# Transformer layer: forgetting and sliding-window attention, then top-4 mixture of experts

A Trainium2 kernel in raw Bass, and a series of changes to it. Each change is traced through the code, then its result is given.

The kernel runs one program per engine inside a single block, and semaphores alone order the engines. ScalarE and VectorE normalize each 128-row tile of `x`, TensorE transposes and projects it into PSUM banks, and eight forgetting heads and eight windowed heads are scored, softmaxed and mixed tile by tile. A bank is handed on and handed back through counts such as `t_full`, `t_free`, `a_full`, `va_ready`, `vb_ready` and `zf_ready`. After the router has placed tokens into slots of 128, Pool gathers rows for each of the 32 experts, TensorE multiplies them with weight chunks held in `ring`, and ScalarE and VectorE apply the clamped gate. Pool then adds each result to `out` with an accumulating indirect DMA, one expert after another.

## The inputs

The reference program's inputs, by name, type and shape:

~~~text
x: float32 [1, 512, 1024]
norm_mix: float32 [1, 1024]
w_in: float32 [1, 1024, 2312]
b_forget: float32 [1, 8]
q_norm_fox: float32 [1, 64]
k_norm_fox: float32 [1, 64]
q_norm_swa: float32 [1, 64]
k_norm_swa: float32 [1, 64]
sinks: float32 [1, 8]
rel_bias: float32 [32, 8]
w_out: float32 [1, 1024, 1024]
norm_moe: float32 [1, 1024]
w_router: float32 [1, 1024, 32]
b_router: float32 [1, 32]
w_up_gate: float32 [1, 32, 1024, 2048]
b_up_gate: float32 [1, 32, 2048]
w_down: float32 [1, 32, 1024, 1024]
b_down: float32 [1, 32, 1024]
~~~

## The kernel

This version passes the check below. Parts that the changes do not touch are left out, as marked.

~~~python
from contextlib import ExitStack
import numpy as np
import concourse.bass as bass
from concourse import mybir
F32 = mybir.dt.float32
BF16 = mybir.dt.bfloat16
U32 = mybir.dt.uint32
I32 = mybir.dt.int32
ALU = mybir.AluOpType
ACT = mybir.ActivationFunctionType
AX = mybir.AxisListType
P = 128
SEQ = 512
D = 1024
TILES = SEQ // P
KT = D // P
HD = 64
HEADS = 8
KV = 2
GROUP = HEADS // KV
BUCKETS = 32
WINDOW = 128
MAX_DISTANCE = 128
EXPERTS = 32
TOPK = 4
LIMIT = 7.0
ALPHA = 1.702
EPS = 1e-6
NEG = -1e30
BAND = 2 * WINDOW
TOEP = 3 * WINDOW
HALF = 512
HW = HEADS * HD
IN_WIDTH = 4 * HW + HEADS + 2 * KV * HD
OUT_ROWS = SEQ + P
OVER = TOPK * SEQ // P - 1
CHUNKS = 12
CHUNK_COLS = 2 * D
QA, KA, VA, FG, QB, KB = 0, HW, 2 * HW, 3 * HW, 3 * HW + HEADS, 4 * HW + HEADS
CH = ["kvf", "ka", "va", "qa", "qb"]
CH_AT = {"ka": KA, "va": VA, "qa": QA, "qb": QB}
KVF = 2 * KV * HD + HEADS
NORMED = ["kvf", "ka", "qa", "qb"]
def later(t):
    return not (isinstance(t, int) and t == 0)
def bucket_table():
# ... lines 47 to 97 left out
def layer_kernel(nc, x, norm_mix, w_in, b_forget, q_norm_fox, k_norm_fox, q_norm_swa, k_norm_swa, sinks,
# ... lines 99 to 101 left out
    T, A = bank_plan(order)
    toep_dram = nc.dram_tensor("toeplitz_rows", [P, HEADS * TOEP], F32, kind="Internal").ap()
    hn2_dram = nc.dram_tensor("normed_rows", [SEQ, D], F32, kind="Internal").ap()
    ctx = ExitStack()
    with ctx:
        def sb(name, shape, dt=F32, at=ctx):
            return at.enter_context(nc.sbuf_tensor(name, shape, dt))
        def sem(name):
            return ctx.enter_context(nc.semaphore(name))
# ... lines 111 to 230 left out
        banks = [ctx.enter_context(nc.psum_tensor(f"bank{i}", [P, HALF], F32)) for i in range(8)]
# ... lines 232 to 311 left out
        def t_filled(eng, key, half=0):
            b, n = T[(key, half)]
            eng.wait_ge(t_full[b], n + 1)
            return b
        def t_evacuated(eng, key, half=0):
            b, n = T[(key, half)]
            eng.wait_ge(t_free[b], n + 1)
        def head_of(i):
            h = i % HEADS
            return i < HEADS, h, h // 2, HD * (h % 2)
        def keys_of(g):
            t, fox = g // 16, g % 16 < HEADS
            first = 0 if fox or t == 0 else t - 1
            return first, t + 1 - first
        block = ctx.enter_context(nc.Block())
        @block.sync
        def _(sp):
            def load_small(dst, src):
                sp.dma_start(dst, src, allow_slow_non_contiguous=True).then_inc(small_loaded, 16)
            def load_x(t):
                if t >= 2:
                    t_filled(sp, ("hn", t - 2), 1)
                sp.dma_start(xt[:, t % 2, :], x[0, t * P:(t + 1) * P, :]).then_inc(x_loaded[t % 2], 16)
            def load_win(n):
                c = CH[n]
                if n >= 2:
                    b, k = A[(("proj", CH[n - 2], TILES - 1), 0)]
                    sp.wait_ge(a_full[b], k + 1)
                dst = w_buf[n % 2]
                if c == "kvf":
                    sp.dma_start(dst[:, :, 0:2 * KV * HD], w_in[0, :, KB:IN_WIDTH].rearrange("(k p) n -> p k n", p=P)
                                 ).then_inc(win_loaded[0], 16)
                    sp.dma_start(dst[:, :, 2 * KV * HD:KVF], w_in[0, :, FG:QB].rearrange("(k p) n -> p k n", p=P)
                                 ).then_inc(win_loaded[0], 16)
                else:
                    sp.dma_start(dst, w_in[0, :, CH_AT[c]:CH_AT[c] + HW].rearrange("(k p) n -> p k n", p=P)
                                 ).then_inc(win_loaded[n % 2], 16)
# ... lines 349 to 351 left out
            for j, g in enumerate((q_norm_fox, k_norm_fox, q_norm_swa, k_norm_swa)):
                for half in range(2):
                    load_small(gcols[half * HD:(half + 1) * HD, j:j + 1], g.rearrange("a d -> d a"))
            load_small(bf_b[:, :], b_forget.broadcast_to([P, HEADS]))
            load_small(sink_b[:, :], sinks.broadcast_to([P, HEADS]))
            load_small(br_b[:, :], b_router.broadcast_to([P, EXPERTS]))
            load_small(wr[:, :, :], w_router[0].rearrange("(k p) n -> p k n", p=P))
            load_small(rel[0:BUCKETS, :], rel_bias)
            load_small(tabs, buckets)
            load_win(0)
            load_x(2)
            load_x(3)
            load_win(1)
            sp.wait_ge(t_free[T[(("toep", HEADS - 2), 0)][0]], T[(("toep", HEADS - 2), 0)][1] + 1)
            sp.wait_ge(t_free[T[(("toep", HEADS - 1), 0)][0]], T[(("toep", HEADS - 1), 0)][1] + 1)
# ... lines 367 to 371 left out
            for h in range(HEADS):
                sp.dma_start(swa_bias[:, h, :], skew[:, h * TOEP:h * TOEP + BAND]).then_inc(bias_loaded, 16)
            def load_chunk(c, e):
                dst = ring[:, c * CHUNK_COLS:(c + 1) * CHUNK_COLS].rearrange("p (k n) -> p k n", k=2)
                k = c % 4
                if c < 8:
                    src = w_up_gate[0, e, k * 2 * P:(k + 1) * 2 * P, (c // 4) * D:(c // 4 + 1) * D]
                else:
                    src = w_down[0, e, k * 2 * P:(k + 1) * 2 * P, :]
                return dst, src.rearrange("(k p) n -> p k n", p=P)
# ... lines 382 to 423 left out
        def _(pool):
            g = nc.gpsimd
            for dst, v in ((ident, 0.0), (ident_b, 0.0), (ones, 1.0), (ones_b, 1.0), (tri, 1.0), (before, 1.0),
                           (causal, 0.0), (expert_row, 0.0)):
                g.memset(dst[:, :], v).then_inc(consts, 1)
            g.memset(head_row[:, :, :], 0.0).then_inc(consts, 1)
            g.iota(iota_slot[:, :], pattern=[[1, SEQ]], base=0, channel_multiplier=0,
                   allow_small_or_imprecise_dtypes=True).then_inc(consts, 1)
            g.iota(iota_exp[:, :], pattern=[[1, EXPERTS]], base=0, channel_multiplier=0,
                   allow_small_or_imprecise_dtypes=True).then_inc(consts, 1)
            g.iota(lane[:, :], pattern=[[0, 1]], base=0, channel_multiplier=1,
                   allow_small_or_imprecise_dtypes=True).then_inc(consts, 1)
            g.iota(slot_trash[:, :], pattern=[[0, 1]], base=SEQ, channel_multiplier=1,
                   allow_small_or_imprecise_dtypes=True).then_inc(consts, 1)
            pool.wait_ge(consts, 13)
            for m in (ident, ident_b):
                g.affine_select(out=m[:, :], in_=m[:, :], compare_op=ALU.not_equal, fill=1.0, base=0,
                                pattern=[[-1, P]], channel_multiplier=1).then_inc(masks_built, 1)
            g.affine_select(out=tri[:, :], in_=tri[:, :], compare_op=ALU.is_ge, fill=0.0, base=0,
                            pattern=[[1, P]], channel_multiplier=-1).then_inc(masks_built, 1)
            g.affine_select(out=before[:, :], in_=before[:, :], compare_op=ALU.is_ge, fill=0.0, base=-1,
# ... lines 445 to 458 left out
            g.memset(ones_f[:, :], 1.0).then_inc(late_consts, 1)
            g.tensor_copy(iota_blk[:, :], iota_slot[:, 0:P]).then_inc(late_consts, 1)
            for j in range(TILES):
                g.memset(idx_rhs[:, j, 0:1], float(P * j - 1024)).then_inc(late_consts, 1)
                g.tensor_copy(idx_rhs[:, j, 1:2], lane[:, :]).then_inc(late_consts, 1)
            pool.wait_ge(late_consts, 3 + 2 * TILES)
            def value(n):
                return n if isinstance(n, int) else pool.to_reg(n)
            def columns(s, e):
                if later(s):
                    pool.wait_ge(idx_psum, s)
                g.tensor_copy(poscol[:, :].unsqueeze(2), posm[:, :, bass.ds(e, 1)]).then_inc(cols_copied, 1)
                g.tensor_copy(idx_rhs[:, :, 2:5].unsqueeze(2), gate_parts[:, :, bass.ds(e, 1), :]
                              ).then_inc(cols_copied, 1)
                copied = value(2 * s + 2)
                pool.wait_ge(consts, 13)
                pool.wait_ge(cols_copied, copied)
                for j in range(TILES):
                    last = g.tensor_scalar(slot_oh[:, j, :], iota_blk[:, :], poscol[:, j:j + 1], None, ALU.is_equal)
                    last.then_inc(onehot_ready, 1)
            def gather(s):
                pool.wait_ge(consts, 13)
                pool.wait_ge(idx_ready, s * 2 + 2)
                if later(s):
                    pool.wait_ge(x_transposed, s)
                pool.indirect_dma_start(
                    out=gx[:, :], out_offset=None, in_=hn2_dram,
                    in_offset=bass.IndirectOffsetOnAxis(ap=gidx[:, 0:1], axis=0),
                    bounds_check=SEQ - 1, oob_is_err=False).then_inc(gathered, 16)
            def select_bias(t, e):
                if later(t):
                    pool.wait_ge(y_psum, t)
                g.tensor_copy(bias_sel[:, :], expert_row[:, bass.ds(e, 1)].broadcast_to([96, P])
                              ).then_inc(sel_ready, 1)
            def scatter(t):
                results, current, before_it = value(t + 1), value(2 * t + 2), value(t * 16)
                pool.wait_ge(consts, 13)
                pool.wait_ge(y_ready, results)
                pool.wait_ge(cur_ready, current)
                if later(t):
                    pool.wait_ge(scattered, before_it)
                pool.indirect_dma_start(
                    out=out, out_offset=bass.IndirectOffsetOnAxis(ap=sidx[:, 0:1], axis=0),
                    in_=y_sb[:, :], in_offset=None, compute_op=ALU.add).then_inc(scattered, 16)
            columns(0, 0)
            pool.wait_ge(rows_stored, 16 * (2 * TILES + 1))
            gather(0)
# ... lines 506 to 515 left out
            scatter(EXPERTS - 1)
            pool.wait_ge(scattered, 16 * EXPERTS)
            pool.wait_ge(over_ready, 1)
            with pool.Fori(0, OVER) as j:
                used = pool.value_load(over_tab[0:1, bass.ds(j + 32, 1)], min_val=0, max_val=1)
                with pool.If(used > 0):
# ... lines 522 to 530 left out
                    scatter(t)
                    pool.wait_ge(scattered, t * 16 + 16)
        @block.scalar
        def _(act):
            a = nc.scalar
            def root(dst, src, eps):
                a.activation(dst, src, ACT.Sqrt, bias=eps).then_inc(rs_ready, 1)
            act.wait_ge(eps_ready, 2)
            def hn(t):
                act.wait_ge(x_loaded[t % 2], 16 * (t // 2 + 1))
                a.activation(s_sb[:, :, :].rearrange("p a n -> p (a n)"), xt[:, t % 2, :], ACT.Square,
                             accum_out=ssx[:, t:t + 1]).then_inc(xn_sq, 1)
                act.wait_ge(xn_sq, t + 1)
                root(rsx[:, t:t + 1], ssx[:, t:t + 1], eps_d[:, :])
            def proj(c, t):
                unit = CH.index(c) * TILES + t
                b, k = A[(("proj", c, t), 0)]
                act.wait_ge(a_full[b], k + 1)
                if c == "va":
                    a.copy(va[:, t, :], acc_ps[b][:, :]).then_inc(va_ready, 1)
                    return
                n = NORMED.index(c) * TILES + t
                w = HW if c != "kvf" else KV * HD
                if n:
                    act.wait_ge(sq_free, n)
                a.activation(sq[:, 0:w], acc_ps[b][:, 0:w], ACT.Square).then_inc(sq_ready, 1)
                heads = HEADS if c != "kvf" else KV
                act.wait_ge(sq_free, n + 1)
                root(rs[:, 0:heads], ss[:, 0:heads], eps_h[:, :])
            def turn(c, t):
                b = t_filled(act, ("turn", c, t))
                cols = slice(t * P, (t + 1) * P)
                dst, j, m = {"qa": (qaT, 0, 4), "ka": (kaT, 1, 4), "qb": (qbT, 2, 4), "kvf": (kbT, 3, 2)}[c]
                act.wait_ge(gcols_ready, 2)
                a.activation(dst[:, :, cols], t_ps[b][:, 0:m * P].rearrange("p (m n) -> p m n", m=m), ACT.Copy,
                             scale=gcols[:, j:j + 1]).then_inc(t_free[b], 1)
            def decay():
                act.wait_ge(f_ready, 1)
                a.activation(ze[:, :, :], za[:, :, :], ACT.Exp, scale=-1.0).then_inc(f_log, 1)
                act.wait_ge(f_log, 1)
                a.activation(ze[:, :, :], ze[:, :, :], ACT.Ln, bias=1.0).then_inc(f_log, 1)
# ... lines 572 to 581 left out
            def probs(g):
                if g % 2 == 0:
                    return
                _, n = keys_of(g)
                b = t_filled(act, ("probs", g))
                if g >= 2:
                    act.wait_ge(value_done, g - 1)
                a.copy(pT[:, g % 2, 0:n * P], t_ps[b][:, 0:n * P]).then_inc(t_free[b], 1)
            def value(g):
                t, i = divmod(g, 16)
                if i == 15:
                    act.wait_ge(sink_in, t + 1)
                    a.activation(sk[:, 1, :], sk[:, 0, :], ACT.Exp).then_inc(sink_exp, 1)
            def mix(t):
                b = t_filled(act, ("mix", t), 1)
                a.copy(mixT[:, 4:8, :], t_ps[b][:, :].rearrange("p (m n) -> p m n", m=4)).then_inc(t_free[b], 1)
            def out1(t):
                act.wait_ge(h_ready, 2 * t + 2)
                if t:
                    act.wait_ge(rows_stored, 32 * t)
                    t_filled(act, ("hn2", t - 1), 1)
                a.activation(hn2[:, :], hb[:, :], ACT.Square, accum_out=ss2[:, 0:1]).then_inc(h_sq, 1)
                act.wait_ge(h_sq, t + 1)
                root(ss2[:, 1:2], ss2[:, 0:1], eps_d[:, :])
            def hn2_(t):
                b = t_filled(act, ("hn2", t), 1)
                a.copy(hn2T[:, 4:8, :], t_ps[b][:, :].rearrange("p (m n) -> p m n", m=4)).then_inc(t_free[b], 1)
            def route(t):
                act.wait_ge(ntop_ready, t + 1)
                a.activation(ex[:, :], top[:, 0:TOPK], ACT.Exp, bias=ntop[:, :], accum_out=exs[:, 0:1]
                             ).then_inc(ex_ready, 1)
# ... lines 613 to 617 left out
            def rows_in(s):
                act.wait_ge(x_transposed, s + 1)
                for half in range(2):
                    a.copy(xT[:, 4 * half:4 * half + 4, :], y_ps[half][:, :].rearrange("p (m n) -> p m n", m=4)
                           ).then_inc(xT_ready, 1)
            def expert(t, ahead):
                act.wait_ge(gmin_ready, t + 1)
                if later(t):
                    act.wait_ge(gs_ready, t)
                a.activation(sig[:, :], gmin[:, :], ACT.Sigmoid, scale=ALPHA).then_inc(sig_ready, 1)
                if ahead:
                    rows_in(t + 1)
                act.wait_ge(act_transposed, t * 2 + 1)
                if later(t):
                    act.wait_ge(y_psum, t)
                a.copy(actT[:, 0:4, :], turn_ps[0][:, :].rearrange("p (m n) -> p m n", m=4)
                       ).then_inc(actT0_ready, 1)
                act.wait_ge(y_psum, t + 1)
                act.wait_ge(cur_ready, t * 2 + 2)
                if later(t):
                    act.wait_ge(scattered, t * 16)
                for half in range(2):
                    last = a.activation(y_sb[:, half * HALF:(half + 1) * HALF], y_ps[half][:, :], ACT.Copy,
                                        scale=gate[:, 0:1])
                last.then_inc(y_ready, 1)
            rows_in(0)
            expert(0, True)
            with act.Fori(1, EXPERTS - 1) as t:
                expert(t, True)
# ... lines 647 to 654 left out
        def _(dve):
            v = nc.vector
            steps = [0]
            def link(ins):
                ins.then_inc(step, 1)
                steps[0] += 1
                dve.wait_ge(step, steps[0])
            v.memset(eps_d[:, :], D * EPS).then_inc(eps_ready, 1)
            v.memset(eps_h[:, :], HD * EPS).then_inc(eps_ready, 1)
            def hn(t):
                dve.wait_ge(rs_ready, t + 1)
                link(v.reciprocal(rsx[:, t:t + 1], rsx[:, t:t + 1]))
                v.tensor_scalar(xt[:, t % 2, :], xt[:, t % 2, :], rsx[:, t:t + 1], None, ALU.mult).then_inc(xn_ready, 1)
                if t == 0:
                    dve.wait_ge(small_loaded, 16 * 15)
                    link(v.tensor_scalar(gmix[:, :], gmix[:, :], D ** 0.5, None, ALU.mult))
                for half in range(2):
                    b = t_filled(dve, ("hn", t), half)
                    v.tensor_tensor(hnT[:, 4 * half:4 * half + 4, t * P:(t + 1) * P],
                                    t_ps[b][:, :].rearrange("p (m n) -> p m n", m=4),
                                    gmix[:, 4 * half:4 * half + 4].unsqueeze(2).broadcast_to([P, 4, P]),
                                    ALU.mult).then_inc(t_free[b], 1)
                if t == 0:
                    for j in (1, 3):
                        v.tensor_scalar(gcols[:, j:j + 1], gcols[:, j:j + 1], HD ** 0.5, None, ALU.mult
                                        ).then_inc(gcols_ready, 1)
                    v.tensor_scalar(nsink[:, :], sink_b[:, :], -1.0, None, ALU.mult).then_inc(step, 1)
                    steps[0] += 1
                    dve.wait_ge(consts, 13)
                    link(v.memset(rel[BUCKETS:BUCKETS + 1, :], 1.0))
                    v.tensor_copy(lams, rel[:, :].unsqueeze(2).broadcast_to([BUCKETS + 1, HEADS, P])
                                  ).then_inc(lams_ready, 1)
            def toep(h):
                b = t_filled(dve, ("toep", h))
                v.tensor_copy(toep_sb[:, h * TOEP:(h + 1) * TOEP], t_ps[b][:, 0:TOEP]).then_inc(t_free[b], 1)
            def proj(c, t):
                if c == "va":
                    return
                b, k = A[(("proj", c, t), 0)]
                n = NORMED.index(c) * TILES + t
                hn_ = HEADS if c != "kvf" else KV
                w = hn_ * HD
                dve.wait_ge(sq_ready, n + 1)
                v.tensor_reduce(ss[:, 0:hn_], sq[:, 0:w].rearrange("p (h d) -> p h d", d=HD), AX.X, ALU.add
                                ).then_inc(sq_free, 1)
                dve.wait_ge(rs_ready, TILES + n + 1)
                link(v.reciprocal(rs[:, 0:hn_], rs[:, 0:hn_]))
                if n >= 2:
                    c2, t2 = NORMED[(n - 2) // TILES], (n - 2) % TILES
                    t_filled(dve, ("turn", c2, t2))
                src = acc_ps[b][:, 0:w].rearrange("p (h d) -> p h d", d=HD)
                r = rs[:, 0:hn_].unsqueeze(2).broadcast_to([P, hn_, HD])
                if c == "kvf":
                    dst = qn[:, n % 2, 0:2 * w].rearrange("p (h u d) -> p u h d", u=2, d=HD)
                    v.tensor_tensor(dst[:, 0, :, :], src, r, ALU.mult).then_inc(qn_ready, 1)
                    v.tensor_tensor(dst[:, 1, :, :], src, r, ALU.mult).then_inc(qn_ready, 1)
                    v.tensor_copy(vb[:, t, :], acc_ps[b][:, KV * HD:2 * KV * HD]).then_inc(vb_ready, 1)
                    v.tensor_tensor(zf[:, t, :], acc_ps[b][:, 2 * KV * HD:KVF], bf_b[:, :], ALU.add
                                    ).then_inc(zf_ready, 1)
                    if t == TILES - 1:
                        dve.wait_ge(zf_ready, TILES)
                        link(v.tensor_scalar(za[:, :, :], zf[:, :, :], -1.0, None, ALU.mult))
                        v.tensor_tensor(za[:, :, :], za[:, :, :], zf[:, :, :], ALU.max).then_inc(f_ready, 1)
                else:
                    v.tensor_tensor(qn[:, n % 2, :].rearrange("p (h d) -> p h d", d=HD), src, r, ALU.mult
                                    ).then_inc(qn_ready, 1)
            def decay():
# ... lines 722 to 733 left out
            def decay_turn():
                b = t_filled(dve, ("decay_turn",))
                src = t_ps[b][0:24, 0:SEQ // 2].bitcast(BF16)
                v.tensor_copy(cT[:, :], src).then_inc(ct_ready, 1)
                v.tensor_scalar(ncT[:, :], src, -1.0, None, ALU.mult).then_inc(t_free[b], 1)
# ... lines 739 to 755 left out
            def probs(g):
                if g % 2:
                    return
                _, n = keys_of(g)
                b = t_filled(dve, ("probs", g))
                if g >= 2:
                    dve.wait_ge(value_done, g - 1)
                v.tensor_copy(pT[:, g % 2, 0:n * P], t_ps[b][:, 0:n * P]).then_inc(t_free[b], 1)
            def value(g):
                t, i = divmod(g, 16)
                if i == 13:
                    dve.wait_ge(score_ready, 16 * t + 16)
                    if t:
                        dve.wait_ge(sink_exp, t)
                    v.tensor_tensor(sk[:, 0, :], sink_b[:, :], negm[:, t % 2, HEADS:], ALU.add).then_inc(sink_in, 1)
                if i == HEADS - 1 or i == 2 * HEADS - 1:
                    fox = i < HEADS
                    lo = 0 if fox else HEADS
                    dve.wait_ge(value_done, g + 1)
                    dve.wait_ge(probs_ready, g + 1)
                    d = den[:, t % 2, lo:lo + HEADS]
                    if not fox:
                        dve.wait_ge(sink_exp, t + 1)
                        link(v.tensor_tensor(d, d, sk[:, 1, :], ALU.add))
                    link(v.reciprocal(rden[:, lo:lo + HEADS], d))
                    if t:
                        t_filled(dve, ("mix", t - 1), 1)
                    elif fox:
                        t_filled(dve, ("turn", "qb", TILES - 1))
                    v.tensor_tensor(o_sb[:, lo * HD:(lo + HEADS) * HD].rearrange("p (h d) -> p h d", d=HD),
                                    o_ps[0 if fox else 1][:, :].rearrange("p (h d) -> p h d", d=HD),
                                    rden[:, lo:lo + HEADS].unsqueeze(2).broadcast_to([P, HEADS, HD]),
                                    ALU.mult).then_inc(mix_ready, 1)
            def mix(t):
                b = t_filled(dve, ("mix", t), 0)
                v.tensor_copy(mixT[:, 0:4, :], t_ps[b][:, :].rearrange("p (m n) -> p m n", m=4)).then_inc(t_free[b], 1)
            def residual(n, t):
                b, k = A[((f"out{n}", t), 0)]
                dve.wait_ge(a_full[b], k + 1)
                dve.wait_ge(h_in, 16 * (t + 1))
                half = hb[:, n * HALF:(n + 1) * HALF]
                v.tensor_tensor(half, acc_ps[b][:, :], half, ALU.add).then_inc(h_ready, 1)
                if n == 1:
                    if t == 0:
# ... lines 800 to 805 left out
            def hn2_(t):
                b = t_filled(dve, ("hn2", t), 0)
                v.tensor_copy(hn2T[:, 0:4, :], t_ps[b][:, :].rearrange("p (m n) -> p m n", m=4)).then_inc(t_free[b], 1)
            def route(t):
                b = t_filled(dve, ("route", t))
                v.tensor_tensor(lg[:, :], t_ps[b][:, 0:EXPERTS], br_b[:, :], ALU.add).then_inc(t_free[b], 1)
                dve.wait_ge(t_free[b], T[(("route", t), 0)][1] + 1)
                link(v.max(top[:, :], lg[:, :]))
# ... lines 814 to 831 left out
            def place():
                b = t_filled(dve, ("place",))
                link(v.scalar_tensor_tensor(
                    out=posm[:, :, :], in0=t_ps[b][:, 0:TILES * EXPERTS].rearrange("p (t e) -> p t e", e=EXPERTS),
                    scalar=1.0, in1=mask[:, :, :], op0=ALU.add, op1=ALU.mult))
                link(v.tensor_scalar(posm[:, :, :], posm[:, :, :], -1.0, None, ALU.add))
                dve.wait_ge(rows_stored, 16 * (2 * TILES + 1))
                dve.wait_ge(ex_ready, TILES)
                v.tensor_copy(ocnt[:, :], t_ps[b][0:EXPERTS, 128:129]).then_inc(placed, 1)
            does = {"hn": hn, "toep": toep, "proj": proj, "decay": decay, "decay_turn": decay_turn,
                    "score": score, "probs": probs, "value": value, "mix": mix,
# ... lines 843 to 847 left out
            def indices(s):
                dve.wait_ge(idx_psum, s + 1)
                if later(s):
                    dve.wait_ge(cur_ready, s * 2)
                v.tensor_reduce(tokf[:, :], gate_ps[0][:, 0:2], AX.X, ALU.add).then_inc(idx_sum, 1)
                v.tensor_reduce(gate_next[:, :], gate_ps[0][:, 2:5], AX.X, ALU.add).then_inc(idx_sum, 1)
# ... lines 854 to 858 left out
                v.tensor_scalar(gidx[:, :], tokf[:, :], 1024.0, None, ALU.add).then_inc(idx_ready, 1)
            def current(t):
                dve.wait_ge(idx_ready, t * 2 + 2)
                if later(t):
                    dve.wait_ge(y_ready, t)
                    dve.wait_ge(scattered, t * 16)
                v.tensor_copy(gate[:, :], gate_next[:, :]).then_inc(cur_ready, 1)
                v.tensor_copy(sidx[:, :], sidx_next[:, :]).then_inc(cur_ready, 1)
            def swiglu_gate(t):
                dve.wait_ge(gate_psum, t + 1)
                if later(t):
                    dve.wait_ge(sig_ready, t)
                for half in range(2):
                    c = slice(half * HALF, (half + 1) * HALF)
                    last = v.tensor_scalar(gmin[:, c], gate_ps[half][:, :], LIMIT, None, ALU.min)
                last.then_inc(gmin_ready, 1)
            def swiglu_rest(t):
# ... lines 876 to 880 left out
                    c = slice(half * HALF, (half + 1) * HALF)
                    v.tensor_scalar(up[:, c], up_ps[half][:, :], LIMIT, -LIMIT, ALU.min, ALU.max).then_inc(up_ready, 1)
                dve.wait_ge(gs_ready, t + 1)
                for half in range(2):
                    c = slice(half * HALF, (half + 1) * HALF)
                    dve.wait_ge(up_ready, t * 2 + half + 1)
                    if later(t) and half == 0:
                        dve.wait_ge(act_transposed, t * 2)
                    v.scalar_tensor_tensor(out=act_sb[:, c], in0=up[:, c], scalar=1.0, in1=gs[:, c],
                                           op0=ALU.add, op1=ALU.mult).then_inc(act_ready, 1)
                dve.wait_ge(act_transposed, t * 2 + 2)
                v.tensor_copy(actT[:, 4:8, :], turn_ps[1][:, :].rearrange("p (m n) -> p m n", m=4)
                              ).then_inc(actT1_ready, 1)
            def expert(t, ahead):
                current(t)
                swiglu_gate(t)
                if ahead:
                    indices(t + 1)
                swiglu_rest(t)
# ... lines 900 to 939 left out
        def _(pe):
            def t_claim(key, half=0):
                b, n = T[(key, half)]
                if n:
                    pe.wait_ge(t_free[b], n)
                return b
            held = {}
            def a_claim(key):
                b, n = A[(key, 0)]
                if n:
                    last = held[b]
                    t = last[-1]
                    if last[0] != "proj":
                        pe.wait_ge(h_ready, 2 * t + int(last[0][-1]) + 1)
                    elif last[1] == "va":
                        pe.wait_ge(va_ready, t + 1)
                    elif last[1] == "kvf":
                        pe.wait_ge(vb_ready, t + 1)
                        pe.wait_ge(zf_ready, t + 1)
                    else:
# ... lines 960 to 962 left out
            def hn(t):
                pe.wait_ge(xn_ready, t + 1)
                if t == 0:
                    pe.wait_ge(masks_built, 11)
                for half in range(2):
                    b = t_claim(("hn", t), half)
                    for m in range(4):
                        k = 4 * half + m
                        last = pe.transpose(t_ps[b][:, m * P:(m + 1) * P], xt[:, t % 2, k * P:(k + 1) * P], ident[:, :])
                    last.then_inc(t_full[b], 1)
            def toep(h):
                if h == 0:
                    pe.wait_ge(lams_ready, 1)
                b = t_claim(("toep", h))
                pe.matmul(t_ps[b][:, 0:TOEP], lams[:, h, :], tabs, start=True, stop=True).then_inc(t_full[b], 1)
            def proj(c, t):
                n = CH.index(c)
                if t == 0:
                    loads = [32, 16, 48, 32, 64]
                    pe.wait_ge(win_loaded[n % 2], loads[n])
                    if n == 0:
                        for u in range(TILES):
                            for half in range(2):
                                t_evacuated(pe, ("hn", u), half)
                w = HW if c != "kvf" else KVF
                b = a_claim(("proj", c, t))
                for k in range(KT):
                    last = pe.matmul(acc_ps[b][:, 0:w], hnT[:, k, t * P:(t + 1) * P], w_buf[n % 2][:, k, 0:w],
                                     start=(k == 0), stop=(k == KT - 1))
                last.then_inc(a_full[b], 1)
            def turn(c, t):
                n = NORMED.index(c) * TILES + t
                pe.wait_ge(qn_ready, 2 * (n + 1) if c == "kvf" else n + 1 + TILES)
                b = t_claim(("turn", c, t))
                m_ = 2 if c == "kvf" else 4
                for m in range(m_):
                    last = pe.transpose(t_ps[b][:, m * P:(m + 1) * P], qn[:, n % 2, m * P:(m + 1) * P], ident[:, :])
                last.then_inc(t_full[b], 1)
            def decay():
                pe.wait_ge(logf_ready, 1)
                b = t_claim(("decay",))
                for t in range(TILES):
                    dst = t_ps[b][:, t * HEADS:(t + 1) * HEADS]
                    for s in range(t):
                        pe.matmul(dst, ones[:, :], logf[:, s, :], start=(s == 0), stop=False)
                    last = pe.matmul(dst, tri[:, :], logf[:, t, :], start=(t == 0), stop=True)
                last.then_inc(t_full[b], 1)
            def decay_turn():
                pe.wait_ge(cpart_ready, 1)
                b = t_claim(("decay_turn",))
                dst = t_ps[b][0:24, 0:SEQ // 2].bitcast(BF16)
                for t in range(TILES):
                    last = pe.transpose(dst[:, t * P:(t + 1) * P], cpart[:, t, :, :].rearrange("p a h -> p (a h)"),
                                        ident_b[:, :])
                last.then_inc(t_full[b], 1)
            def score(g):
                t, i = divmod(g, 16)
# ... lines 1020 to 1043 left out
            def probs(g):
                _, n = keys_of(g)
                pe.wait_ge(probs_ready, g + 1)
                b = t_claim(("probs", g))
                for m in range(n):
                    last = pe.transpose(t_ps[b][:, m * P:(m + 1) * P], p_sb[:, g % 2, m * P:(m + 1) * P], ident[:, :])
                last.then_inc(t_full[b], 1)
            def value(g):
                t, i = divmod(g, 16)
                fox, h, _, _ = head_of(i)
                first, n = keys_of(g)
                t_evacuated(pe, ("probs", g))
                if g == 0:
                    pe.wait_ge(va_ready, TILES)
                if g == HEADS:
                    pe.wait_ge(vb_ready, TILES)
                if t and h == 0:
                    pe.wait_ge(mix_ready, 2 * t - (1 if fox else 0))
                dst = o_ps[0 if fox else 1][:, h * HD:(h + 1) * HD]
                for m in range(n):
                    val = va[:, first + m, h * HD:(h + 1) * HD] if fox else \
                        vb[:, first + m, (h // GROUP) * HD:(h // GROUP + 1) * HD]
                    last = pe.matmul(dst, pT[:, g % 2, m * P:(m + 1) * P], val, start=(m == 0), stop=(m == n - 1))
                last.then_inc(value_done, 1)
            def mix(t):
                pe.wait_ge(mix_ready, 2 * t + 2)
                for half in range(2):
                    b = t_claim(("mix", t), half)
                    for m in range(4):
                        k = 4 * half + m
                        last = pe.transpose(t_ps[b][:, m * P:(m + 1) * P], o_sb[:, k * P:(k + 1) * P], ident[:, :])
                    last.then_inc(t_full[b], 1)
            def outp(n, t):
                if n == 0:
# ... lines 1078 to 1086 left out
            def hn2_(t):
                pe.wait_ge(hn2_ready, t + 1)
                for half in range(2):
                    b = t_claim(("hn2", t), half)
                    for m in range(4):
                        k = 4 * half + m
                        last = pe.transpose(t_ps[b][:, m * P:(m + 1) * P], hn2[:, k * P:(k + 1) * P], ident[:, :])
                    last.then_inc(t_full[b], 1)
            def route(t):
                t_evacuated(pe, ("hn2", t), 0)
                t_evacuated(pe, ("hn2", t), 1)
                b = t_claim(("route", t))
                for k in range(KT):
                    last = pe.matmul(t_ps[b][:, 0:EXPERTS], hn2T[:, k, :], wr[:, k, :], start=(k == 0),
                                     stop=(k == KT - 1))
                last.then_inc(t_full[b], 1)
            def place():
                pe.wait_ge(mask_ready, TILES)
# ... lines 1105 to 1110 left out
                for s in range(TILES):
                    last = pe.matmul(t_ps[b][0:EXPERTS, 128:129], mask_b[:, s, :], ones_b[:, 0:1], start=(s == 0),
                                     stop=(s == TILES - 1))
                last.then_inc(t_full[b], 1)
            does = {"hn": hn, "toep": toep, "proj": proj, "turn": turn, "decay": decay, "decay_turn": decay_turn,
                    "score": score, "probs": probs, "value": value, "mix": mix,
# ... lines 1117 to 1121 left out
            def chunk(c):
                return ring[:, c * CHUNK_COLS:(c + 1) * CHUNK_COLS].rearrange("p (k n) -> p k n", k=2)
            def indices(s):
                pe.wait_ge(onehot_ready, s * TILES + TILES)
                for j in range(TILES):
                    last = pe.matmul(gate_ps[0][:, 0:5], slot_oh[:, j, :], idx_rhs[:, j, :], start=(j == 0),
                                     stop=(j == TILES - 1))
                last.then_inc(idx_psum, 1)
            def turn_rows(s, results):
                pe.wait_ge(gathered, s * 16 + 16)
                if later(results):
                    pe.wait_ge(y_ready, results)
                for k in range(KT):
                    last = pe.transpose(y_ps[k // 4][:, (k % 4) * P:(k % 4 + 1) * P], gx[:, k * P:(k + 1) * P],
                                        ident[:, :])
                last.then_inc(x_transposed, 1)
            def products(t, dst, stat, chunks, start):
                for c in chunks:
                    pe.wait_ge(w_loaded[c], t * 16 + 16)
                    for k in range(2):
                        kt = 2 * (c % 4) + k
                        for n in range(2):
                            last = pe.matmul(dst[n][:, :], stat[:, kt, :], chunk(c)[:, k, n * HALF:(n + 1) * HALF],
                                             start=(start and kt == 0), stop=False)
                    if c % 4 != 3:
                        last.then_inc(chunk_used, 1)
                    else:
                        last.then_inc(chunk_used, 1)
            def biases(dst, col, done):
                for n in range(2):
                    last = pe.matmul(dst[n][:, :], bias_sel[:, :], bias_tab[:, col + n * HALF:col + (n + 1) * HALF],
                                     start=False, stop=True)
                last.then_inc(done, 1)
            def expert(t, ahead):
                pe.wait_ge(xT_ready, t * 2 + 2)
                pe.wait_ge(idx_ready, t * 2 + 2)
                if later(t):
                    pe.wait_ge(gmin_ready, t)
                products(t, gate_ps, xT, range(0, 4), True)
                pe.wait_ge(sel_ready, t + 1)
                biases(gate_ps, 0, gate_psum)
                if later(t):
                    pe.wait_ge(up_ready, t * 2)
                products(t, up_ps, xT, range(4, 6), True)
                if ahead:
                    pe.wait_ge(gmin_ready, t + 1)
                    indices(t + 1)
                products(t, up_ps, xT, range(6, 8), False)
                biases(up_ps, D, up_psum)
                if ahead:
                    turn_rows(t + 1, t)
                for half in range(2):
                    pe.wait_ge(act_ready, t * 2 + half + 1)
                    if later(t):
                        pe.wait_ge(actT1_ready if half else actT0_ready, t)
                    for m in range(4):
                        k = 4 * half + m
                        last = pe.transpose(turn_ps[half][:, m * P:(m + 1) * P], act_sb[:, k * P:(k + 1) * P],
                                            ident[:, :])
                    last.then_inc(act_transposed, 1)
                if ahead:
                    pe.wait_ge(xT_ready, t * 2 + 4)
                elif later(t):
                    pe.wait_ge(y_ready, t)
                pe.wait_ge(actT0_ready, t + 1)
                products(t, y_ps, actT, range(8, 10), True)
                pe.wait_ge(actT1_ready, t + 1)
                products(t, y_ps, actT, range(10, 12), False)
                biases(y_ps, 2 * D, y_psum)
# ... lines 1191 to 1196 left out
            pe.matmul(turn_ps[1][:, 0:48], ones_f[:, :], ooh[:, :, :].rearrange("p a j -> p (a j)"),
                      start=True, stop=True).then_inc(over_pe, 1)
            turn_rows(0, 0)
            pe.wait_ge(bias_ready, 1)
# ... lines 1201 to 1211 left out
_INS = ["x", "norm_mix", "w_in", "b_forget", "q_norm_fox", "k_norm_fox", "q_norm_swa", "k_norm_swa", "sinks",
        "rel_bias", "w_out", "norm_moe", "w_router", "b_router", "w_up_gate", "b_up_gate", "w_down", "b_down"]
def kernel(**inputs):
# ... lines 1215 to 1220 left out
    for name in _INS:
        a = _np.ascontiguousarray(inputs[name])
        arrays[f"in_{name}_dram"] = a
        args.append(nc.dram_tensor(f"in_{name}_dram", a.shape, _mybir.dt.from_np(a.dtype), kind="ExternalInput").ap())
    table = bucket_table()
    arrays["in_buckets_dram"] = table
    args.append(nc.dram_tensor("in_buckets_dram", table.shape, _mybir.dt.float32, kind="ExternalInput").ap())
    args.append(nc.dram_tensor("out_0_dram", (OUT_ROWS, D), _mybir.dt.float32, kind="ExternalOutput").ap())
# ... lines 1229 to 1232 left out
~~~

## The check

Each version is built for the chip and then run in the instruction-level simulator with its race detector on. The run must end, and the outputs must be finite and agree with the reference within bounds. A version can fail by a data race (a PSUM bank conflict among them), a semaphore race, a deadlock, NaN or inf, wrong values, a read of memory that it has not written, or a refusal by the build. The simulator fills memory that was never written with NaN and refuses most reads of bytes that still belong to an earlier tile.

## Change 1, to the kernel above

~~~diff
--- before.py
+++ after.py
@@ -470,14 +470,11 @@
                 g.tensor_copy(poscol[:, :].unsqueeze(2), posm[:, :, bass.ds(e, 1)]).then_inc(cols_copied, 1)
                 g.tensor_copy(idx_rhs[:, :, 2:5].unsqueeze(2), gate_parts[:, :, bass.ds(e, 1), :]
                               ).then_inc(cols_copied, 1)
-                copied = value(2 * s + 2)
-                pool.wait_ge(consts, 13)
-                pool.wait_ge(cols_copied, copied)
+                pool.wait_ge(cols_copied, 2 * s + 2)
                 for j in range(TILES):
                     last = g.tensor_scalar(slot_oh[:, j, :], iota_blk[:, :], poscol[:, j:j + 1], None, ALU.is_equal)
                     last.then_inc(onehot_ready, 1)
             def gather(s):
-                pool.wait_ge(consts, 13)
                 pool.wait_ge(idx_ready, s * 2 + 2)
                 if later(s):
                     pool.wait_ge(x_transposed, s)
~~~

The change has columns pass 2 * s + 2 straight to the wait on cols_copied, without value, and drops the repeated waits on consts from columns and gather. Two things are to be checked: whether the wait on cols_copied holds at the right count for both an integer and a loop-valued s, and whether an earlier Pool wait already covers every constant that columns and gather depend on.

Each call of `columns` raises `cols_copied` twice: once on the `tensor_copy` into `poscol`, once on the copy into `idx_rhs[:, :, 2:5]`. Call s therefore brings the count to 2 * s + 2, which is 2 for s = 0 and 4 for s = 1. The helper `value` returned an integer unchanged and put a loop expression into a register. Pool already hands such expressions straight to a wait: `gather` has `pool.wait_ge(idx_ready, s * 2 + 2)`. The threshold is the same number either way, so all TILES one-hot compares stay behind both copies.

For `consts`, eight memsets from the tuple, the memset of `head_row` and four iotas make 13 increments. Pool meets `pool.wait_ge(consts, 13)` right after the `slot_trash` iota, before it builds the masks. `columns` reads `iota_blk`, which stands behind the later wait `pool.wait_ge(late_consts, 3 + 2 * TILES)`. `gather` reads `gidx` and `hn2_dram` and writes `gx`; `idx_ready`, `rows_stored` and `x_transposed` guard these. Both dropped waits repeated a condition that Pool had already passed.

Verdict: it passes the check.

Result: the version passed the check.

## Change 2, on top of change 1

~~~diff
--- before.py
+++ after.py
@@ -462,8 +462,6 @@
                 g.memset(idx_rhs[:, j, 0:1], float(P * j - 1024)).then_inc(late_consts, 1)
                 g.tensor_copy(idx_rhs[:, j, 1:2], lane[:, :]).then_inc(late_consts, 1)
             pool.wait_ge(late_consts, 3 + 2 * TILES)
-            def value(n):
-                return n if isinstance(n, int) else pool.to_reg(n)
             def columns(s, e):
                 if later(s):
                     pool.wait_ge(idx_psum, s)
@@ -488,12 +486,10 @@
                 g.tensor_copy(bias_sel[:, :], expert_row[:, bass.ds(e, 1)].broadcast_to([96, P])
                               ).then_inc(sel_ready, 1)
             def scatter(t):
-                results, current, before_it = value(t + 1), value(2 * t + 2), value(t * 16)
-                pool.wait_ge(consts, 13)
-                pool.wait_ge(y_ready, results)
-                pool.wait_ge(cur_ready, current)
+                pool.wait_ge(y_ready, t + 1)
+                pool.wait_ge(cur_ready, 2 * t + 2)
                 if later(t):
-                    pool.wait_ge(scattered, before_it)
+                    pool.wait_ge(scattered, t * 16)
                 pool.indirect_dma_start(
                     out=out, out_offset=bass.IndirectOffsetOnAxis(ap=sidx[:, 0:1], axis=0),
                     in_=y_sb[:, :], in_offset=None, compute_op=ALU.add).then_inc(scattered, 16)
@@ -554,6 +550,8 @@
                 heads = HEADS if c != "kvf" else KV
                 act.wait_ge(sq_free, n + 1)
                 root(rs[:, 0:heads], ss[:, 0:heads], eps_h[:, :])
+                if c == "kvf":
+                    a.copy(vb[:, t, :], acc_ps[b][:, KV * HD:2 * KV * HD]).then_inc(vb_ready, 1)
             def turn(c, t):
                 b = t_filled(act, ("turn", c, t))
                 cols = slice(t * P, (t + 1) * P)
@@ -705,7 +703,6 @@
                     dst = qn[:, n % 2, 0:2 * w].rearrange("p (h u d) -> p u h d", u=2, d=HD)
                     v.tensor_tensor(dst[:, 0, :, :], src, r, ALU.mult).then_inc(qn_ready, 1)
                     v.tensor_tensor(dst[:, 1, :, :], src, r, ALU.mult).then_inc(qn_ready, 1)
-                    v.tensor_copy(vb[:, t, :], acc_ps[b][:, KV * HD:2 * KV * HD]).then_inc(vb_ready, 1)
                     v.tensor_tensor(zf[:, t, :], acc_ps[b][:, 2 * KV * HD:KVF], bf_b[:, :], ALU.add
                                     ).then_inc(zf_ready, 1)
                     if t == TILES - 1:
~~~

The change removes Pool's value helper, simplifies scatter's waits, and moves the vb copy from VectorE to ScalarE. Two things are to be checked: whether scatter's direct thresholds and remaining waits give the order it needs for integer and run-time t, and whether ScalarE's read of acc_ps[b] for vb is ordered against VectorE's accesses to that bank and TensorE's refill of it.

For `scatter`, one expert adds 1 to `y_ready`, 2 to `cur_ready` in `current`, and 16 to `scattered`. The direct thresholds t + 1, 2 * t + 2 and t * 16 equal what `value` delivered for an integer or a loop value. `sidx` and `y_sb` come from VectorE and ScalarE, so the early `pool.wait_ge(consts, 13)` suffices. This place holds.

In `proj("kvf", 0)`, n is 0. ScalarE squares columns 0 to 127 of the bank, waits on `sq_free`, and issues `root`, whose increment takes `rs_ready` to 5 after four from `hn`. ScalarE then starts the new copy from `acc_ps[b][:, KV * HD:2 * KV * HD]`, columns 128 to 255.

VectorE waits for exactly that 5 in `dve.wait_ge(rs_ready, TILES + n + 1)`, takes the reciprocal, and multiplies `src`, columns 0 to 127 of the same `acc_ps[b]`. The root precedes the copy, and VectorE's `proj` never awaits `vb_ready`. Each of the eight matmuls wrote all 264 columns, so they share a bank. The Trainium skill's page "PSUM — Partial Sum Buffer" counts read against read in one bank and quadrant as a collision, disjoint columns included. `a_claim` still holds TensorE's refill behind `vb_ready` and `zf_ready`, but the two readers race.

Verdict: it fails with a data race.

Result: the version failed with a data race.

~~~text
PsumBankConflict: PSUM bank conflict (core 0): DVE READ(bank0) and the earlier Activation READ(bank0) both use PSUM bank 0, partitions 0-31, and nothing orders them: the earlier instruction is Activation instruction #11 and engine DVE is only synchronized with Activation instructions through #10. Two engines may not access one 2048-byte PSUM bank within the same 32-partition quadrant at the same time, reads included and whether or not their bytes overlap (here partitions 0-127 on Activation and 0-127 on DVE): the bank is one single-ported RAM per partition and the hardware does not arbitrate. On trn2 the NEFF runs to completion and NRT reports TRAINIUM_NC_ERROR_TYPE_PSUM_COLLISION (NRT_EXEC_COMPLETED_WITH_ERR, code 1004), a colliding read can return corrupted data and a colliding Activation or DVE write is mostly dropped; measured for every pairing of a PE write, an Activation read or write and a DVE read or write in one block, clean across quadrants and across banks. Order the two with a semaphore wait, or put them on different banks. (neuron-cc's scheduler fences such pairs, in a pass concourse does not run; Tile serializes the accesses to each PSUM bank.)
[cut]
~~~

## Change 3, to the kernel above

~~~diff
--- before.py
+++ after.py
@@ -491,12 +491,10 @@
                 g.tensor_copy(bias_sel[:, :], expert_row[:, bass.ds(e, 1)].broadcast_to([96, P])
                               ).then_inc(sel_ready, 1)
             def scatter(t):
-                results, current, before_it = value(t + 1), value(2 * t + 2), value(t * 16)
-                pool.wait_ge(consts, 13)
-                pool.wait_ge(y_ready, results)
-                pool.wait_ge(cur_ready, current)
+                pool.wait_ge(y_ready, t + 1)
+                pool.wait_ge(cur_ready, 2 * t + 2)
                 if later(t):
-                    pool.wait_ge(scattered, before_it)
+                    pool.wait_ge(scattered, t * 16)
                 pool.indirect_dma_start(
                     out=out, out_offset=bass.IndirectOffsetOnAxis(ap=sidx[:, 0:1], axis=0),
                     in_=y_sb[:, :], in_offset=None, compute_op=ALU.add).then_inc(scattered, 16)
~~~

The change lets scatter hand its thresholds directly to wait_ge instead of through value, and drops its wait on consts. Two things are to be checked: whether the waits on y_ready, cur_ready and scattered receive the same counts for integer and run-time t, and whether everything the dropped consts wait guarded is already complete and ordered before scatter's indirect DMA.

Per expert, ScalarE raises `y_ready` once, on the second activation into `y_sb`; VectorE's `current` raises `cur_ready` twice, for `gate` and `sidx`; the indirect DMA raises `scattered` by 16. The waits ask for t + 1, 2 * t + 2 and t * 16: 1 and 2 for t = 0, and 32, 64 and 496 for t = 31. `value` left integers alone and only put loop expressions into registers. Pool already passes such expressions directly, in `pool.wait_ge(idx_ready, s * 2 + 2)` and `pool.wait_ge(y_psum, t)`. The counts are unchanged, and each accumulating DMA starts only after every earlier one has posted its full 16.

The dropped wait asked for 13 on `consts`: eight memsets from the tuple, `head_row`, and four iotas. Pool passes `pool.wait_ge(consts, 13)` before the first `affine_select`, far ahead of any `scatter`. The DMA itself reads `sidx`, filled by VectorE and covered by `cur_ready`, and `y_sb`, filled by ScalarE and covered by `y_ready`. Neither is a Pool constant. The accumulate also reads `out`, and the earlier adds to it are covered by `scattered`.

Verdict: it passes the check.

Result: the version passed the check.

## Change 4, to the kernel above

~~~diff
--- before.py
+++ after.py
@@ -659,11 +659,8 @@
                 ins.then_inc(step, 1)
                 steps[0] += 1
                 dve.wait_ge(step, steps[0])
-            v.memset(eps_d[:, :], D * EPS).then_inc(eps_ready, 1)
-            v.memset(eps_h[:, :], HD * EPS).then_inc(eps_ready, 1)
             def hn(t):
                 dve.wait_ge(rs_ready, t + 1)
-                link(v.reciprocal(rsx[:, t:t + 1], rsx[:, t:t + 1]))
                 v.tensor_scalar(xt[:, t % 2, :], xt[:, t % 2, :], rsx[:, t:t + 1], None, ALU.mult).then_inc(xn_ready, 1)
                 if t == 0:
                     dve.wait_ge(small_loaded, 16 * 15)
@@ -698,7 +695,6 @@
                 v.tensor_reduce(ss[:, 0:hn_], sq[:, 0:w].rearrange("p (h d) -> p h d", d=HD), AX.X, ALU.add
                                 ).then_inc(sq_free, 1)
                 dve.wait_ge(rs_ready, TILES + n + 1)
-                link(v.reciprocal(rs[:, 0:hn_], rs[:, 0:hn_]))
                 if n >= 2:
                     c2, t2 = NORMED[(n - 2) // TILES], (n - 2) % TILES
                     t_filled(dve, ("turn", c2, t2))
~~~

The change removes VectorE's memsets of eps_d and eps_h and the reciprocals of rsx and rs in hn and proj. Two things are to be checked: whether eps_d and eps_h are written and eps_ready reaches the 2 that ScalarE awaits, and whether rsx and rs hold the reciprocal roots when the multiplications that normalize xt and fill qn read them.

ScalarE executes `act.wait_ge(eps_ready, 2)` ahead of all its work. The 2 counts the two memsets, of `eps_d` and of `eps_h`, each carrying `.then_inc(eps_ready, 1)`. The diff deletes both, so the count stays at 0 and ScalarE stops there, before its `hn(0)` can issue the Square or `root`.

VectorE's `hn(0)` opens with `dve.wait_ge(rs_ready, t + 1)`, which needs 1. That increment comes from `root`, a ScalarE instruction behind the stopped wait, so VectorE stops as well. Its multiplication of `xt` would raise `xn_ready`, and TensorE's `hn(0)` needs `xn_ready` at 1 before it transposes. SP's `load_x(2)` in turn waits for those transposes through `t_filled(sp, ("hn", t - 2), 1)`. Every engine on the normalization path is parked, and the source of it all is a count that never rises.

The second place holds a second fault: without the reciprocals, `rsx` and `rs` hold the roots themselves, so `xt` and `qn` would be multiplied where they must be divided. VectorE stops in front of the first of these multiplications, so the deadlock is met first.

Verdict: it deadlocks.

Result: the version deadlocked.

~~~text
DeadlockException: Deadlock detected!
simulate(): machine quiescent with 19 timeline(s) still parked — deadlock:
  core 0 I-1273: parked on SemWait { wait: SyncWait { sync_type: semaphore, id: 114, ant_name: Some("rs_ready"), wait_mode: sem_ge_imm, wait_value: Some(1), wait_reg: None }, receive_overhead_ns: 7 }
  core 0 I-1275: parked on DeviceAcquire { device: Engine { engine: DVE, component: WAIT_STAGE }, role: OTHER, parts: DeviceParts { mask: 65535, mode: 0 } }
  core 0 I-1277: parked on DeviceAcquire { device: Engine { engine: DVE, component: WAIT_STAGE }, role: OTHER, parts: DeviceParts { mask: 65535, mode: 0 } }
  core 0 I-2214: parked on SemWait { wait: SyncWait { sync_type: semaphore, id: 112, ant_name: Some("xn_ready"), wait_mode: sem_ge_imm, wait_value: Some(1), wait_reg: None }, receive_overhead_ns: 12 }
[cut]
~~~

## Change 5, on top of change 3

~~~diff
--- before.py
+++ after.py
@@ -462,22 +462,17 @@
                 g.memset(idx_rhs[:, j, 0:1], float(P * j - 1024)).then_inc(late_consts, 1)
                 g.tensor_copy(idx_rhs[:, j, 1:2], lane[:, :]).then_inc(late_consts, 1)
             pool.wait_ge(late_consts, 3 + 2 * TILES)
-            def value(n):
-                return n if isinstance(n, int) else pool.to_reg(n)
             def columns(s, e):
                 if later(s):
                     pool.wait_ge(idx_psum, s)
                 g.tensor_copy(poscol[:, :].unsqueeze(2), posm[:, :, bass.ds(e, 1)]).then_inc(cols_copied, 1)
                 g.tensor_copy(idx_rhs[:, :, 2:5].unsqueeze(2), gate_parts[:, :, bass.ds(e, 1), :]
                               ).then_inc(cols_copied, 1)
-                copied = value(2 * s + 2)
-                pool.wait_ge(consts, 13)
-                pool.wait_ge(cols_copied, copied)
+                pool.wait_ge(cols_copied, 2 * s + 2)
                 for j in range(TILES):
                     last = g.tensor_scalar(slot_oh[:, j, :], iota_blk[:, :], poscol[:, j:j + 1], None, ALU.is_equal)
                     last.then_inc(onehot_ready, 1)
             def gather(s):
-                pool.wait_ge(consts, 13)
                 pool.wait_ge(idx_ready, s * 2 + 2)
                 if later(s):
                     pool.wait_ge(x_transposed, s)
@@ -882,7 +877,7 @@
                 for half in range(2):
                     c = slice(half * HALF, (half + 1) * HALF)
                     dve.wait_ge(up_ready, t * 2 + half + 1)
-                    if later(t) and half == 0:
+                    if t is not 0 and half == 0:
                         dve.wait_ge(act_transposed, t * 2)
                     v.scalar_tensor_tensor(out=act_sb[:, c], in0=up[:, c], scalar=1.0, in1=gs[:, c],
                                            op0=ALU.add, op1=ALU.mult).then_inc(act_ready, 1)
@@ -972,7 +967,7 @@
                 if h == 0:
                     pe.wait_ge(lams_ready, 1)
                 b = t_claim(("toep", h))
-                pe.matmul(t_ps[b][:, 0:TOEP], lams[:, h, :], tabs, start=True, stop=True).then_inc(t_full[b], 1)
+                pe.matmul(t_ps[b][:, 0:TOEP], lams[:, h, :], tabs[:, :], start=True, stop=True).then_inc(t_full[b], 1)
             def proj(c, t):
                 n = CH.index(c)
                 if t == 0:
@@ -1127,7 +1122,7 @@
                 last.then_inc(idx_psum, 1)
             def turn_rows(s, results):
                 pe.wait_ge(gathered, s * 16 + 16)
-                if later(results):
+                if results is not 0:
                     pe.wait_ge(y_ready, results)
                 for k in range(KT):
                     last = pe.transpose(y_ps[k // 4][:, (k % 4) * P:(k % 4 + 1) * P], gx[:, k * P:(k + 1) * P],
@@ -1153,12 +1148,12 @@
             def expert(t, ahead):
                 pe.wait_ge(xT_ready, t * 2 + 2)
                 pe.wait_ge(idx_ready, t * 2 + 2)
-                if later(t):
+                if t is not 0:
                     pe.wait_ge(gmin_ready, t)
                 products(t, gate_ps, xT, range(0, 4), True)
                 pe.wait_ge(sel_ready, t + 1)
                 biases(gate_ps, 0, gate_psum)
-                if later(t):
+                if t is not 0:
                     pe.wait_ge(up_ready, t * 2)
                 products(t, up_ps, xT, range(4, 6), True)
                 if ahead:
@@ -1170,7 +1165,7 @@
                     turn_rows(t + 1, t)
                 for half in range(2):
                     pe.wait_ge(act_ready, t * 2 + half + 1)
-                    if later(t):
+                    if t is not 0:
                         pe.wait_ge(actT1_ready if half else actT0_ready, t)
                     for m in range(4):
                         k = 4 * half + m
@@ -1179,7 +1174,7 @@
                     last.then_inc(act_transposed, 1)
                 if ahead:
                     pe.wait_ge(xT_ready, t * 2 + 4)
-                elif later(t):
+                elif t is not 0:
                     pe.wait_ge(y_ready, t)
                 pe.wait_ge(actT0_ready, t + 1)
                 products(t, y_ps, actT, range(8, 10), True)
~~~

The change removes Pool's value helper and the repeated consts waits, replaces several later tests with is not 0, and slices tabs explicitly in toep. Two things are to be checked: whether columns and gather remain ordered behind the constants and copies they read, with no call to value left, and whether each is not 0 test agrees with later for every argument passed.

Pool passes `pool.wait_ge(consts, 13)` after nine memsets and four iotas, then the wait on `late_consts` at 11, and only then calls `columns(0, 0)`. In call s the two copies bring `cols_copied` to 2 * s + 2, and the direct wait asks for that number before the compares read `poscol`. `gather` reads `gidx` behind `idx_ready` and refills `gx` behind `x_transposed`; neither buffer is a constant. In the version it starts from, `scatter` already passes its thresholds directly, so the call in `columns` goes together with the Pool helper. The functions named `value` in other engines' programs are separate.

Of the arguments passed, `later` is false only for the integer 0. The first trip passes that integer, as in `turn_rows(0, 0)`, and CPython keeps one object for it, so `is not 0` is false there too. A nonzero integer or a loop value is another object, and both tests are true. In `t is not 0 and half == 0` the identity test binds first, as the call did. `tabs[:, :]` selects every element of `tabs`, so the matmul reads the same operand.

Verdict: it passes the check.

Result: the version passed the check.
